# A change to a kernel

A Trainium2 kernel in Tile. Each change is traced through the code before it is run; then its result is given, and at the end why.

## The inputs

From the reference program:

~~~python
D_MODEL = 1024
BATCH = 1
SEQ = 1024
DEPTH = 1
DEC_BATCH = 1
DEC_SEQ = 32
PAST_LEN = 512
CHUNK = 64
Q_BLOCK = 128
EPS = 1e-6
GLA_HEADS = 4
GLA_DK = D_MODEL // 2 // GLA_HEADS
GLA_DV = D_MODEL // GLA_HEADS
GLA_KEY = GLA_HEADS * GLA_DK
GLA_VAL = GLA_HEADS * GLA_DV
GLA_RANK = 16
GLA_TAU = 16.0
DIFF_HEADS = 8
DIFF_HD = D_MODEL // (2 * DIFF_HEADS)
DIFF_VD = 2 * DIFF_HD
DIFF_QK = DIFF_HEADS * 2 * DIFF_HD
DIFF_VAL = DIFF_HEADS * DIFF_VD
ROT_DIM = DIFF_HD // 4
ROPE_THETA = 500000.0
IN_SIZES = (GLA_KEY, GLA_KEY, GLA_VAL, GLA_RANK, GLA_VAL,
            DIFF_QK, DIFF_QK, DIFF_VAL, DIFF_VAL,
            D_MODEL, D_MODEL)
IN_TOTAL = sum(IN_SIZES)
IN_SPLITS = tuple(int(s) for s in np.cumsum(IN_SIZES)[:-1])
kernel_name = 'hybrid_gla_diffattn_stream_step'
F32 = jnp.float32
_drawn_inputs = setup_inputs
def setup_inputs(seed: int = 0) -> dict:
    key = jax.random.key(seed)
    ks = jax.random.split(key, 20)
    n = jax.random.normal
    return {
        'x_prompt': n(ks[0], (BATCH, SEQ, D_MODEL), F32),
        'x_sample': n(ks[1], (DEC_BATCH, DEC_SEQ, D_MODEL), F32),
        'cache_diff_k': n(ks[2], (DEPTH, DEC_BATCH, PAST_LEN, DIFF_HEADS, DIFF_VD), F32),
        'cache_diff_v': n(ks[3], (DEPTH, DEC_BATCH, PAST_LEN, DIFF_HEADS, DIFF_VD), F32),
        'state_gla': n(ks[4], (DEPTH, DEC_BATCH, GLA_HEADS, GLA_DK, GLA_DV), F32),
        'pre_norm_g': 1.0 + 0.05 * n(ks[5], (DEPTH, D_MODEL), F32),
        'w_in': n(ks[6], (DEPTH, D_MODEL, IN_TOTAL), F32) * D_MODEL ** -0.5,
        'gla_w_a2': n(ks[7], (DEPTH, GLA_RANK, GLA_KEY), F32) * GLA_RANK ** -0.5,
        'gla_b_a': 0.1 * n(ks[8], (DEPTH, GLA_KEY), F32),
        'gla_norm_g': 1.0 + 0.05 * n(ks[9], (DEPTH, GLA_DV), F32),
        'diff_lambda_q1': 0.1 * n(ks[10], (DEPTH, DIFF_HD), F32),
        'diff_lambda_k1': 0.1 * n(ks[11], (DEPTH, DIFF_HD), F32),
        'diff_lambda_q2': 0.1 * n(ks[12], (DEPTH, DIFF_HD), F32),
        'diff_lambda_k2': 0.1 * n(ks[13], (DEPTH, DIFF_HD), F32),
        'diff_subln_g': 1.0 + 0.05 * n(ks[14], (DEPTH, DIFF_VD), F32),
        'w_proj_gla': n(ks[15], (DEPTH, GLA_VAL, D_MODEL), F32) * GLA_VAL ** -0.5,
        'w_proj_diff': n(ks[16], (DEPTH, DIFF_VAL, D_MODEL), F32) * DIFF_VAL ** -0.5,
        'w_out': n(ks[17], (DEPTH, D_MODEL, D_MODEL), F32) * D_MODEL ** -0.5,
        'post_norm_g': 1.0 + 0.05 * n(ks[18], (DEPTH, D_MODEL), F32),
    }
def setup_inputs(seed=0):
    import zlib
    import numpy as np
    out = dict(_drawn_inputs(seed))
    spreads = {}
    factors = {}
    for name, (base, spread) in spreads.items():
        noise = np.random.default_rng([zlib.crc32(name.encode()), seed]).standard_normal(out[name].shape)
        drawn = base * np.exp(spread * noise) if base else spread * noise
        out[name] = __import__('jax').numpy.asarray(drawn.astype(out[name].dtype))
    for name, factor in factors.items():
        out[name] = (out[name] * factor).astype(out[name].dtype)
    return out
~~~

## The kernel

This version passes the check below. Parts that the changes do not touch are left out, as marked.

~~~python
import math
from contextlib import ExitStack, nullcontext
import numpy as np
import concourse.bass as bass
import concourse.tile as tile
from concourse import mybir
from concourse._compat import with_exitstack
from concourse.masks import make_identity
F32 = mybir.dt.float32
F32R = mybir.dt.float32r
I32 = mybir.dt.int32
AF = mybir.ActivationFunctionType
ALU = mybir.AluOpType
AX = mybir.AxisListType
PSUM = bass.MemoryType.PSUM
DRAM = bass.MemoryType.DRAM
P = 128
NP = 1024
NS = 32
T = NP + NS
D = 1024
KT = D // P
PAST = 512
GH, GDV = 4, 256
DH, HD = 8, 64
NQ = NP // P
EPS = 1e-6
WC = 352
CHUNKS = [(c * WC, WC) for c in range(T // WC)]
TAU = 16.0
GATE_LIM = 60.0
LAM_INIT = 0.8 - 0.6 * math.exp(0.0)
LEVELS = [64, 32, 16, 8, 4, 2, 1]
BLK_GQ, BLK_GK, BLK_GG, BLK_DQ, BLK_DK, BLK_DG, BLK_MA, BLK_MB = 0, 4, 8, 16, 24, 32, 40, 48
BLK_PG, BLK_PD = 56, 64
GATES_GLA = [0, 1, 1, 1, 1]
GATES_DIFF = [2, 1, 1, 1, 1, 1, 1, 2, 2]
N = {"fin": 1, "rr": 3, "q": 2, "k": 4, "fill": 2, "first": 200, "evac": 1200, "lead": 2}
W = {
# ... lines 40 to 47 left out
    def __init__(self, banks):
        self.t = 0.0
        self.at = {}
        self.banks = {k: [0.0] * n for k, n in banks.items()}
        self.held = []
    def mark(self, event):
        self.at[event] = self.t
    def free(self, tag, latency):
        self.held.remove(tag)
        self.banks[tag].append(self.t + latency)
    def divide(self, banks):
        assert not self.held
        self.banks = {k: [self.t] * n for k, n in banks.items()}
    def _ready(self, step):
        _, needs, banks = step
        r = max([self.at.get(e, math.inf) + lat for e, lat in needs], default=0.0)
        for tag in set(banks):
            n = banks.count(tag)
            have = sorted(self.banks[tag])
            r = max(r, have[n - 1] if len(have) >= n else math.inf)
        return r
# ... lines 69 to 89 left out
    def _next(self, h):
        with h[2]():
            h[1] = next(h[0], None)
@with_exitstack
def hybrid_step_kernel(ctx: ExitStack, tc: tile.TileContext, a):
    nc = tc.nc
    mm = nc.tensor.matmul
    act = nc.scalar.activation
    ve = nc.vector
    dma = nc.sync.dma_start
    st = nc.sync.dma_start
    def pool(name, bufs=1, **kw):
        return tc.alloc_tile_pool(name=name, bufs=bufs, **kw)
    dram = ctx.enter_context(tc.tile_pool(name="dram", bufs=1, space=DRAM))
    cst = ctx.enter_context(tc.tile_pool(name="cst", bufs=1))
    xp = ctx.enter_context(tc.tile_pool(name="xp", bufs=1))
    BANKS = {"pj": (2, 512), "s": (2, 1024), "t": (1, 512), "o": (1, 512)}
    BANKS_GLA = {"pj": (3, 512), "s": (2, 512), "t": (1, 512), "o": (2, 512)}
    psum = {}
    def divide(banks):
        if psum:
            psum.pop("pool").release()
        psum["pool"] = tc.alloc_tile_pool(name="pp", bufs=1, space=PSUM, reuse_waits="tile")
        psum["banks"] = banks
    def bank_of(tag, name):
        n, width = psum["banks"][tag]
        return psum["pool"].tile([P, width], F32, tag=tag, bufs=n, name=name)
    def bank(name):
        return bank_of("pj", name)
    def dbank(name):
        return bank_of("s", name)
    def tbank(name):
        return bank_of("t", name)
    def obank(name):
        return bank_of("o", name)
    divide(BANKS)
    ident = cst.tile([P, P], F32, name="ident")
    make_identity(nc, ident)
    eps = cst.tile([P, 1], F32, name="eps")
    ve.memset(eps, EPS)
    mhalf = cst.tile([P, 4], F32, name="mhalf")
    nc.gpsimd.memset(mhalf, -0.5)
    def rsqrt_mean(s, w, n, cnt):
        ve.tensor_scalar(s[0:w, 0:n], s[0:w, 0:n], 1.0 / cnt, EPS, op0=ALU.mult, op1=ALU.add)
        nc.gpsimd.tensor_tensor(s[0:w, 0:n], s[0:w, 0:n], mhalf[0:w, 0:n], op=ALU.pow)
    one_h = cst.tile([P, P], F32, name="one_h")
    ve.memset(one_h, 1.0 / P)
    causal = cst.tile([P, P], F32, name="causal")
# ... lines 138 to 140 left out
    vecs = cst.tile([P, 40], F32, name="vecs")
    g_pre, b_gate, g_gla, g_sub = vecs[:, 0:8], vecs[:, 8:12], vecs[:, 12:14], vecs[:, 14:15]
    gvd = dram.tile([T, D], F32, name="gvd")
    ygd = dram.tile([KT, P, T], F32, name="ygd")
    ydd = dram.tile([KT, P, T], F32, name="ydd")
    thd = dram.tile([2, KT, P, T], F32, name="thd")
    ptd = dram.tile([KT, P, T], F32, name="ptd")
    msd = dram.tile([DH, NP], F32, name="msd")
    rsd = dram.tile([DH, NP], F32, name="rsd")
    def x_pair(name):
        return [xp.tile([P, n, 2, T], F32R, tag=f"x{n}", name=f"{name}{n}") for n in (6, 2)]
    X = x_pair("X")
    xs = [X[k // 6][:, k % 6] for k in range(KT)]
    wp = pool("wp", bufs=2)
    v1 = pool("v1")
    ssx = v1.tile([P, NQ + 1], F32, name="ssx")
    xrs = {}
    def norm_square(i):
        t0 = i * P
        w = P if i < NQ else NS
        xn = v1.tile([P, D], F32, tag="xn", bufs=2, name="xn")
        dma(xn[0:w], a["xn"][t0 : t0 + w, :])
        xr = v1.tile([P, KT, P], F32, tag="xr", bufs=2, name="xr")
        dma(xr[:, :, 0:w], a["xT"][i] if i < NQ else a["xTs"])
        if i == 0:
            dma(vecs, a["vecs"])
        s = ssx[0:w, i : i + 1]
        act(xn[0:w], xn[0:w], AF.Square, accum_out=s)
        rsqrt_mean(ssx[:, i : i + 1], w, 1, D)
        xrs[i] = xr
    def norm_scale(i):
        w = P if i < NQ else NS
        ps = tbank("ps_n")
        mm(ps[:, 0:w], ssx[0:w, i : i + 1].to_broadcast([w, P]), ident[0:w, 0:w], start=True, stop=True)
        return xrs[i], ps, i * P, w
    def norm_apply(xr, ps, t0, w, g):
        lo, n = (0, 6) if g == 0 else (6, 2)
        for k in range(lo, lo + n):
            ve.scalar_tensor_tensor(xr[:, k, 0:w], xr[:, k, 0:w], g_pre[:, k : k + 1], ps[:, 0:w],
                                    op0=ALU.mult, op1=ALU.mult)
        act(X[g][:, :, 0, t0 : t0 + w], xr[:, lo : lo + n, 0:w], AF.Copy)
    def norm_low(xr, ps, t0, w, g):
        lo, n = (0, 6) if g == 0 else (6, 2)
        ve.tensor_tensor(X[g][:, :, 1, t0 : t0 + w], xr[:, lo : lo + n, 0:w], X[g][:, :, 0, t0 : t0 + w].bitcast(F32),
                         op=ALU.subtract)
    def norm_tile(i):
        s = norm_scale(i)
        for step in (norm_apply, norm_low):
            for g in range(2):
                step(*s, g)
    def sample_pair(src, name):
        t = cst.tile([P, KT, 2 * NS], F32R, tag="pair", name=name)
        for k in range(KT):
            nc.gpsimd.tensor_copy(t[:, k, :].rearrange("p (s n) -> p s n", s=2), src[k][:, :, NP:T].bitcast(F32))
        return t
    def sample_mm(ps, pair, wh, wl):
        mm(ps[0:64], pair[:, 0, :], wh[:, 0, :], start=True, stop=False)
        for k in range(KT):
            mm(ps[0:32], pair[:, k, 0:NS], wl[:, k, :], start=False, stop=False)
        for k in range(1, KT):
            mm(ps[0:64], pair[:, k, :], wh[:, k, :], start=False, stop=(k == KT - 1))
    def value_weights(u):
        wr = v1.tile([P, KT, 512], F32, tag="wr", name="wr")
        wh = v1.tile([P, KT, 512], F32R, tag="wh", bufs=2, name="wh")
        wl = v1.tile([P, KT, 512], F32R, tag="wl", bufs=2, name="wl")
        for k in range(0, KT, 2):
            k2 = slice(k, k + 2)
            dma(wr[:, k2], a["wv"][u, :, k2])
            yield wh, wl
            act(wh[:, k2], wr[:, k2], AF.Copy)
            yield wh, wl
            ve.tensor_tensor(wl[:, k2], wr[:, k2], wh[:, k2].bitcast(F32), op=ALU.subtract)
            yield wh, wl
    def value_tile(u, i, ps):
        t0 = i * P
        dst = (gvd if u < 2 else a["newv"])[:, (u % 2) * 512 : (u % 2) * 512 + 512]
        vo = v1.tile([P, 512], F32, tag="vo", bufs=2, name="vo")
        if i < NQ:
            act(vo, ps, AF.Copy)
            st(dst[t0 : t0 + P, :], vo)
        else:
            act(vo[0:32], ps[32:64], AF.Copy)
            ve.tensor_tensor(vo[0:32], ps[0:32], vo[0:32], op=ALU.add)
            st(dst[NP:T, :], vo[0:32])
    def value_mm(i, wh, wl, meanwhile=lambda: None):
        ps = bank("ps_v")
        if i == NQ:
            sample_mm(ps, xsm, wh, wl)
            return ps
        t0 = i * P
        for k in range(KT):
            if k == 2:
                meanwhile()
            xk = xs[k]
            mm(ps, xk[:, 0, t0 : t0 + P], wh[:, k, :], start=(k == 0), stop=False)
            mm(ps, xk[:, 1, t0 : t0 + P], wh[:, k, :], start=False, stop=False)
            mm(ps, xk[:, 0, t0 : t0 + P], wl[:, k, :], start=False, stop=(k == KT - 1))
        return ps
    rp = pool("rp", side="right", reuse_waits="tile")
    gst = rp.tile([96, T], F32R, name="gst")
    a2s = rp.tile([96, 512], F32R, name="a2s")
    def gate_weights():
        nc.gpsimd.memset(gst.bitcast(F32), 0.0)
        nc.gpsimd.memset(a2s.bitcast(F32), 0.0)
        a2r = v1.tile([16, 512], F32, tag="xn", bufs=2, name="a2r")
        dma(a2r, a["wa2"])
        act(a2s[0:16], a2r, AF.Copy)
        act(a2s[32:48], a2r, AF.Copy)
        ve.tensor_tensor(a2s[64:80], a2r, a2s[0:16].bitcast(F32), op=ALU.subtract)
        wg_raw = v1.tile([P, KT, 16], F32, name="wg_raw")
        dma(wg_raw, a["wgr"])
        wgs = v1.tile([P, KT, 48], F32R, name="wgs")
        nc.gpsimd.memset(wgs.bitcast(F32), 0.0)
        act(wgs[:, :, 0:16], wg_raw, AF.Copy)
        ve.tensor_tensor(wgs[:, :, 32:48], wg_raw, wgs[:, :, 0:16].bitcast(F32), op=ALU.subtract)
        return wgs
    def gate_rank(wgs):
        for t0, n in CHUNKS:
            ps = bank("ps_gr")
            for k in range(KT):
                mm(ps[0:48, :n], wgs[:, k, :], xs[k][:, 0, t0 : t0 + n], start=(k == 0), stop=(k == KT - 1))
                if k < KT - 1:
                    mm(ps[0:16, :n], wgs[:, k, 0:16], xs[k][:, 1, t0 : t0 + n], start=False, stop=False)
                if k == KT - 2:
                    mm(ps[0:16, :n], wgs[:, k + 1, 0:16], xs[k + 1][:, 1, t0 : t0 + n], start=False, stop=False)
            g1 = v1.tile([16, WC], F32, tag="xr", bufs=2, name="g1")
            act(g1, ps[32:48, :n], AF.Copy)
            g2 = v1.tile([16, WC], F32, tag="xr", bufs=2, name="g2")
# ... lines 269 to 272 left out
    E = mybir.EngineType
    with tc.manual_schedule(engines={E.PE, E.Activation, E.DVE, E.Pool}):
        def warm(n):
            ps = obank("ps_warm")
            for _ in range(n):
                mm(ps[:, 0:P], one_h, one_h, start=True, stop=True)
# ... lines 279 to 283 left out
        def weights(n):
            for _ in range(n):
                wv = next(w0)
            return wv
# ... lines 288 to 296 left out
        wv = weights(3)
        ps = bank("ps_v")
        def first(p, ks):
            for k in ks:
                mm(ps, xs[k][:, p == 1, 0:P], wv[p == 2][:, k, :], start=(p == k == 0), stop=(p == 2 and k == KT - 1))
        first(0, range(6))
        first(1, range(6))
# ... lines 304 to 306 left out
        norm_apply(*s, 1)
        for p, ks in ((0, (6, 7)), (1, (6, 7)), (2, range(8))):
            first(p, ks)
        norm_low(*s, 0)
        norm_low(*s, 1)
        norm_square(2)
        w0 = value_weights(1)
        nxt = weights(1)
        for i in range(1, NQ + 1):
            value_tile(0, i - 1, ps)
            if i == NQ:
                xsm = sample_pair(xs, "xsm")
            def meanwhile():
                norm_tile(i + 1)
                if i < NQ - 1:
                    norm_square(i + 2)
                if i in (3, 4, 5, 6):
                    weights(3 if i < 6 else 2)
            ps = value_mm(i, *wv, meanwhile)
        value_tile(0, NQ, ps)
        wgs = gate_weights()
        gg_half = cst.tile([P, 2], F32, name="gg_half")
        ve.tensor_scalar(gg_half, g_gla, 0.5, None, op0=ALU.mult)
        gs_half = cst.tile([P, 1], F32, name="gs_half")
        ve.tensor_scalar(gs_half, g_sub, 0.5 * (1.0 - LAM_INIT), None, op0=ALU.mult)
        lv = cst.tile([P, 4, HD], F32, name="lv")
        dma(lv, a["lamv"].unsqueeze(0).to_broadcast([P, 4, HD]))
        lp = cst.tile([P, 2, HD], F32, name="lp")
        ve.tensor_tensor(lp, lv[:, 0:2, :], lv[:, 2:4, :], op=ALU.mult)
        ls = cst.tile([P, 2], F32, name="ls")
        ve.tensor_reduce(ls, lp, axis=AX.X, op=ALU.add)
        le = cst.tile([P, 2], F32, name="le")
        act(le, ls, AF.Exp)
        neglam = cst.tile([P, 1], F32, name="neglam")
        ve.tensor_tensor(neglam, le[:, 1:2], le[:, 0:1], op=ALU.subtract)
        ve.tensor_scalar(neglam, neglam, LAM_INIT, None, op0=ALU.subtract)
        coef = cst.tile([P, 1], F32, name="coef")
        ve.memset(coef, 1.0)
        for r in (32, 96):
            ve.tensor_copy(coef[r : r + 32], neglam[r : r + 32])
        wv = nxt
    for u in range(1, 4):
        nxt = list(value_weights(u + 1))[-1] if u < 3 else None
        for i in range(NQ + 1):
            value_tile(u, i, value_mm(i, *wv))
        wv = nxt
        if u == 1:
            gate_rank(wgs)
    v1.release()
    tp = pool("tp", side="right", reuse_waits="tile")
    divide(BANKS_GLA)
    S = Order({tag: n for tag, (n, _) in BANKS_GLA.items()})
    def odd(pl, k, n, **kw):
        return pl.tile([P, k * n + 32], F32R, **kw)[:, 16 : 16 + k * n].rearrange("p (k n) -> p k n", k=k)
    def wtile(b):
        wr = wp.tile([P, KT, P], F32, tag="wr", bufs=1, name="wr")
        dma(wr, a["w128"][b])
        wh = odd(wp, KT, P, tag="wh", name="wh")
        act(wh, wr, AF.Copy)
        wl = odd(wp, KT, P, tag="wl", name="wl")
        nc.gpsimd.tensor_tensor(wl, wr, wh.bitcast(F32), op=ALU.subtract)
        return wh, wl
    def proj(w, src, evac):
        wh, wl = w
        for t0, n in CHUNKS:
            ps = bank("ps_w")
            for k in range(KT):
                mm(ps[:, :n], wh[:, k, :], src[k][:, 0, t0 : t0 + n], start=(k == 0), stop=False)
                mm(ps[:, :n], wl[:, k, :], src[k][:, 0, t0 : t0 + n], start=False, stop=False)
                mm(ps[:, :n], wh[:, k, :], src[k][:, 1, t0 : t0 + n], start=False, stop=(k == KT - 1))
            evac(ps[:, :n], slice(t0, t0 + n))
    def fill(jobs, src):
        w = wtile(jobs[0][0])
        for ji, (b, event, begin, needs) in enumerate(jobs):
            wh, wl = w
            evac = done = None
            for t0, n in CHUNKS:
                ps = None
                for k in range(KT):
                    if k % N["fill"] == 0:
# ... lines 387 to 391 left out
                        if ps is None:
                            ps = bank("ps_w")
                    mm(ps[:, :n], wh[:, k, :], src[k][:, 0, t0 : t0 + n], start=(k == 0), stop=False)
                    mm(ps[:, :n], wl[:, k, :], src[k][:, 0, t0 : t0 + n], start=False, stop=False)
                    mm(ps[:, :n], wh[:, k, :], src[k][:, 1, t0 : t0 + n], start=False, stop=(k == KT - 1))
                with tc.high_priority(offset=N["evac"]):
# ... lines 398 to 400 left out
            S.mark(event)
    def silu_into(dst):
        def evac(ps, sl):
            act(dst[:, sl], ps, AF.Tanh, scale=0.5)
            ve.scalar_tensor_tensor(dst[:, sl], dst[:, sl], 1.0, ps, op0=ALU.add, op1=ALU.mult)
        return evac
    def gate_job(b, w, j):
        def begin():
            th = rp.tile([P, T], F32, tag="gate", name="gate")
            return (lambda ps, sl: act(th[:, sl], ps, AF.Tanh, scale=0.5)), (lambda: st(thd[w, j], th))
        return b, ("gate", w, j), begin, []
    gp = pool("gp", reuse_waits="tile")
    ones = gp.tile([P, P], F32, name="ones")
    ve.memset(ones, 1.0)
    gq, gk, gsg, gst8 = {}, {}, {}, {}
    def gla_job(b, h, store, name, scale, needs):
        def begin():
            store[h] = gp.tile([P, T], F32, tag=name, name=name)
            return (lambda ps, sl: act(store[h][:, sl], ps, AF.Copy, scale=scale)), (lambda: None)
        return b, (name, h), begin, needs
    def gla_silu_job(h, e):
        def begin():
            gsg[h, e] = tp.tile([P, T], F32, tag=f"sg{e}", name="sg")
            return silu_into(gsg[h, e]), (lambda: None)
        return BLK_GG + 2 * h + e, ("sg", h, e), begin, [(("gla", h - 1), 0.0)] if h else []
    def gla_prep(h):
        b = tp.tile([P, T], F32, tag="b", name="b")
        t1 = gp.tile([P, T], F32, tag="t1", name="t1")
        t2 = gp.tile([P, T], F32, tag="t2", name="t2")
# ... lines 430 to 440 left out
        ve.tensor_tensor(t2, t2, t1, op=ALU.subtract)
        for c0 in range(0, T, P):
            n = min(P, T - c0)
            ve.tensor_tensor_scan(b[:, c0 : c0 + n], ones[:, :n], t2[:, c0 : c0 + n], 0.0, op0=ALU.mult, op1=ALU.add)
        fm = gp.tile([P, 1], F32, tag="fm", name="fm")
        ve.tensor_reduce(fm, b, axis=AX.X, op=ALU.min)
# ... lines 447 to 449 left out
        f1 = gp.tile([1, 1], F32, tag="f1", name="f1")
        ve.tensor_reduce(f1, pf[0:1, 0:P], axis=AX.X, op=ALU.min)
        fl = gp.tile([1, 1], I32, tag="fl", name="fl")
        ve.tensor_scalar(fl, f1, -TAU * GATE_LIM, None, op0=ALU.is_lt)
        S.free("t", W["pf_t"])
        act(t1, b, AF.Exp, scale=1.0 / TAU)
# ... lines 456 to 459 left out
        qh = gp.tile([P, T], F32R, tag="qh", bufs=2, name="qh")
        ql = gp.tile([P, T], F32R, tag="ql", bufs=2, name="ql")
        kh = gp.tile([P, T], F32R, tag="kh", name="kh")
        kl = gp.tile([P, T], F32R, tag="kl", name="kl")
        ve.tensor_tensor(t1, q, t1, op=ALU.mult)
        act(qh, t1, AF.Copy)
        ve.tensor_tensor(ql, t1, qh.bitcast(F32), op=ALU.subtract)
        ve.tensor_tensor(t2, k, t2, op=ALU.mult)
        act(kh, t2, AF.Copy)
        ve.tensor_tensor(kl, t2, kh.bitcast(F32), op=ALU.subtract)
        S.mark(("qk", h))
        ar = gp.tile([P, 9, P], F32, tag="ar", name="ar")
        for c0 in (0, 4):
            yield 1.3, [(("qk", h), W["qk"])], ["t"]
            ps = tbank("ps_a")
            for c in range(c0, c0 + 4):
                sl = slice(c * P, c * P + P)
                o = ps[:, (c - c0) * P : (c - c0 + 1) * P]
                mm(o, kh[:, sl], qh[:, sl], start=True, stop=False)
                mm(o, kl[:, sl], qh[:, sl], start=False, stop=False)
                mm(o, kh[:, sl], ql[:, sl], start=False, stop=True)
            ve.tensor_tensor(ar[:, c0 : c0 + 4, :], ps.rearrange("p (c s) -> p c s", s=P),
                             causal.unsqueeze(1).to_broadcast([P, 4, P]), op=ALU.mult)
            S.free("t", W["a_t"])
        yield 0.1, [], ["t"]
        sl = slice(NP, T)
        ps = tbank("ps_as")
        mm(ps[0:NS, 0:NS], kh[:, sl], qh[:, sl], start=True, stop=False)
        mm(ps[0:NS, 0:NS], kl[:, sl], qh[:, sl], start=False, stop=False)
        mm(ps[0:NS, 0:NS], kh[:, sl], ql[:, sl], start=False, stop=True)
        ve.tensor_tensor(ar[0:NS, 8, 0:NS], ps[0:NS, 0:NS], causal[0:NS, 0:NS], op=ALU.mult)
        S.free("t", W["as_t"])
        S.mark(("a", h))
        gst8[h] = q, k, b, qh, ql, ar, fl
    def gla_exact(h):
        q, k, b, qh, ql, ar, fl = gst8[h]
        flag = nc.values_load(fl[0:1, 0:1], min_val=0, max_val=1)
        with tc.If(flag > 0):
            for li, half in enumerate(LEVELS + [0]):
                mask = gp.tile([P, P], F32, tag="sm", name="mask")
                dma(mask, a["masks"][li])
                if half:
                    blk = 2 * half
                    ncol = T if blk <= NS else NP
                    e1 = gp.tile([P, T], F32, tag="t1", name="e1")
                    e2 = gp.tile([P, T], F32, tag="t2", name="e2")
                    bv = b[:, :ncol].rearrange("p (c s) -> p c s", s=blk)
                    ref = bv[:, :, half - 1 : half].to_broadcast([P, ncol // blk, blk])
                    for dst, i0, i1, src in ((e1, bv, ref, q), (e2, ref, bv, k)):
                        dv = dst[:, :ncol].rearrange("p (c s) -> p c s", s=blk)
                        ve.tensor_tensor(dv, i0, i1, op=ALU.subtract)
                        ve.tensor_scalar(dst[:, :ncol], dst[:, :ncol], 0.0, None, op0=ALU.min)
                        act(dst[:, :ncol], dst[:, :ncol], AF.Exp, scale=1.0 / TAU)
                        ve.tensor_tensor(dst[:, :ncol], dst[:, :ncol], src[:, :ncol], op=ALU.mult)
                else:
                    e1, e2, ncol = q, k, T
                for c in range(9 if ncol == T else 8):
                    w = P if c < 8 else NS
                    ps = tbank("ps_e")
                    mm(ps[0:w, 0:w], e2[:, c * P : c * P + w], e1[:, c * P : c * P + w], start=True, stop=True)
                    if li == 0 or (c == 8 and half == NS // 2):
                        ve.tensor_tensor(ar[0:w, c, 0:w], ps[0:w, 0:w], mask[0:w, 0:w], op=ALU.mult)
                    else:
                        tm = gp.tile([P, P], F32, tag="sqj", name="tm")
                        ve.tensor_tensor(tm[0:w, 0:w], ps[0:w, 0:w], mask[0:w, 0:w], op=ALU.mult)
                        ve.tensor_tensor(ar[0:w, c, 0:w], ar[0:w, c, 0:w], tm[0:w, 0:w], op=ALU.add)
    def gla_head(h):
        q, k, b, qh, ql, ar, fl = gst8[h]
        ah = gp.tile([P, 9, P], F32R, tag="ah", name="ah")
        al = gp.tile([P, 9, P], F32R, tag="al", name="al")
        for r, c in ((P, slice(0, 8)), (NS, slice(8, 9))):
            w = P if r == P else NS
            act(ah[0:r, c, 0:w], ar[0:r, c, 0:w], AF.Copy)
            ve.tensor_tensor(al[0:r, c, 0:w], ar[0:r, c, 0:w], ah[0:r, c, 0:w].bitcast(F32), op=ALU.subtract)
        eb = gp.tile([P, 9], F32, tag="eb", name="eb")
        bv = b[:, 0:NP].rearrange("p (c s) -> p c s", s=P)
        act(eb[:, 0:8], bv[:, :, P - 1], AF.Exp, scale=1.0 / TAU)
        act(eb[:, 8:9], b[:, T - 1 : T], AF.Exp, scale=1.0 / TAU)
        ve.tensor_tensor(bv, bv[:, :, P - 1 : P].to_broadcast([P, 8, P]), bv, op=ALU.subtract)
        ve.tensor_tensor(b[:, NP:T], b[:, T - 1 : T].to_broadcast([P, NS]), b[:, NP:T], op=ALU.subtract)
        act(b, b, AF.Exp, scale=1.0 / TAU)
        ve.tensor_tensor(k, k, b, op=ALU.mult)
        kdh = odd(gp, 9, P, tag="kdh", name="kdh")
        kdl = odd(gp, 9, P, tag="kdl", name="kdl")
        S.mark(("kd", h))
        for c0, n, w in ((8, 1, NS), (0, 4, P), (4, 4, P)):
            yield 0.11 * n, [(("kd", h), W["kd"])], ["t"]
            ps = tbank("ps_kt")
            for c in range(c0, c0 + n):
                nc.tensor.transpose(ps[0:w, (c - c0) * P : (c - c0 + 1) * P], k[:, c * P : c * P + w], ident)
            pv = ps[0:w, 0 : n * P].rearrange("p (c s) -> p c s", s=P)
            act(kdh[0:w, c0 : c0 + n, :], pv, AF.Copy)
            ve.tensor_tensor(kdl[0:w, c0 : c0 + n, :], pv, kdh[0:w, c0 : c0 + n, :].bitcast(F32), op=ALU.subtract)
            S.free("t", W["kt_t"])
            S.mark(("kt", h, c0))
        vq = {}
        def load_v(pr):
            n, w = (2, P) if pr < 4 else (1, NS)
            vr = tp.tile([P, 2, GDV], F32, tag="vr", name="vr")
            vh = gp.tile([P, 2, GDV], F32R, tag="vh", bufs=2, name="vh")
            vl = gp.tile([P, 2, GDV], F32R, tag="vl", bufs=2, name="vl")
            dma(vr[0:w, 0:n, :], gvd[pr * 2 * P : pr * 2 * P + n * w, h * GDV : (h + 1) * GDV]
                .rearrange("(c p) e -> p c e", p=w))
            act(vh[0:w, 0:n], vr[0:w, 0:n], AF.Copy)
            nc.gpsimd.tensor_tensor(vl[0:w, 0:n], vr[0:w, 0:n], vh[0:w, 0:n].bitcast(F32), op=ALU.subtract)
            S.mark(("v", h, pr))
            vq[pr] = vh, vl
        load_v(4)
        for grp in (2, 0, 1):
            cs = range(grp * 4, grp * 4 + 4) if grp < 2 else range(8, 9)
            n, w = len(cs), P if grp < 2 else NS
            o_sb = tp.tile([P, 4, GDV], F32, tag="o", name="o_sb")
            ss = gp.tile([P, 4], F32, tag="ss", bufs=2, name="ss")
            if grp == 2:
                s_raw = gp.tile([P, GDV], F32, tag="s_raw", bufs=2, name="s_raw")
# ... lines 575 to 582 left out
            for c in cs:
# ... lines 584 to 595 left out
                s_raw = gp.tile([P, GDV], F32, tag="s_raw", bufs=2, name="s_new")
# ... lines 597 to 619 left out
                sqj = gp.tile([P, GDV], F32, tag="sqj", name="sqj")
# ... lines 621 to 627 left out
            for e in range(2):
# ... lines 629 to 632 left out
                yt = tp.tile([P, 512], F32, tag="yt", name="yt")
# ... lines 634 to 641 left out
    PE = {mybir.EngineType.PE}
    def prep_thread():
        for h in range(GH):
            if h:
                yield 0.0, [(("kd", h - 1), 0.0)], []
            yield from gla_prep(h)
            yield 0.4, [(("a", h), W["a"])], []
            gla_exact(h)
            S.mark(("if", h))
    def gla_thread():
        for h in range(GH):
            yield 0.0, [(("if", h), 0.0)], []
            yield from gla_head(h)
# ... lines 655 to 662 left out
    with tc.manual_schedule(engines=PE):
# ... lines 664 to 670 left out
    ct = dp.tile([P, T], F32, name="ct")
    dma(ct, a["ropec"])
    stb = dp.tile([P, T], F32, name="stb")
    dma(stb, a["ropes"])
    sw = dp.tile([P, T], F32, name="sw")
    nc.gpsimd.memset(sw, 0.0)
    for n, dt, tags in ((T, F32, ("rr",)), (NP, F32R, ("q00", "q10")), (NP, F32, ("p0", "p0", "p1")),
                        (NP + 32, F32R, ("vh", "vl")), (NQ * 256, F32R, ("ah", "al")),
                        (NP, F32R, ("k0", "k1", "kl0", "kl1", "q01", "q11"))):
        for tag in tags:
            dp.tile([P, n], dt, tag=tag, bufs=tags.count(tag), name="first")
    qsam, ksam, sgs = {}, {}, {}
    smp = tp.tile([P, 32, NS], F32, tag="b", name="smp")
# ... lines 684 to 686 left out
    def sam(n, h):
        return smp[:, 20 + 4 * n + h % 4, :]
    dqs, dks, dsg = {}, {}, {}
    def parts(n, cnt):
        return [slice(i * n // cnt, (i + 1) * n // cnt) for i in range(cnt)]
    SC = HD ** -0.5
    def rot_job(b, event, needs, split):
        def begin():
            r = dp.tile([P, T], F32, tag="rr", name="rr")
            def done():
                for m in range(2):
                    o = m * HD
                    dma(sw[o : o + 8], r[o + 8 : o + 16])
                    dma(sw[o + 8 : o + 16], r[o : o + 8])
                nc.gpsimd.tensor_tensor(sw, sw, stb, op=ALU.mult)
                for c in parts(T, N["rr"]):
                    ve.tensor_tensor(r[:, c], r[:, c], ct[:, c], op=ALU.mult)
                for c in parts(T, N["rr"]):
                    ve.tensor_tensor(r[:, c], r[:, c], sw[:, c], op=ALU.add)
                split(r)
            return (lambda ps, sl: act(r[:, sl], ps, AF.Copy)), done
        return b, event, begin, needs
    def split_q(h):
        def f(r):
            q0 = dp.tile([P, NP], F32R, tag=f"q0{h % 2}", name="q0")
            q1 = dp.tile([P, NP], F32R, tag=f"q1{h % 2}", name="q1")
# ... lines 713 to 723 left out
    def split_k(h):
        def f(r):
            st(a["newk"][h], r)
            k0 = dp.tile([P, NP], F32R, tag="k0", name="k0")
            k1 = dp.tile([P, NP], F32R, tag="k1", name="k1")
            kl0 = dp.tile([P, NP], F32R, tag="kl0", name="kl0")
            kl1 = dp.tile([P, NP], F32R, tag="kl1", name="kl1")
            for c in parts(NP, N["k"]):
                act(k0[0:64, c], r[0:64, c], AF.Copy)
                act(k1[64:128, c], r[64:128, c], AF.Copy)
                ve.tensor_tensor(kl0[0:64, c], r[0:64, c], k0[0:64, c].bitcast(F32), op=ALU.subtract)
                ve.tensor_tensor(kl1[64:128, c], r[64:128, c], k1[64:128, c].bitcast(F32), op=ALU.subtract)
            for t, src, dst in ((k0, 0, 64), (k1, 64, 0), (kl0, 0, 64), (kl1, 64, 0)):
                dma(t[dst : dst + 64].bitcast(F32), t[src : src + 64].bitcast(F32))
            ksam[h] = sam(1, h)
            act(ksam[h], r[:, NP:T], AF.Copy)
            dks[h] = (k0, k1), (kl0, kl1)
        return f
    def dgate_job(h):
        def begin():
            dsg[h] = tp.tile([P, T], F32, tag="sg0", name="sg")
            def done():
                sgs[h] = sam(2, h)
                nc.gpsimd.tensor_copy(sgs[h], dsg[h][:, NP:T])
            return silu_into(dsg[h]), done
        return BLK_DG + h, ("dg", h), begin, [(("fin", h - 1), 0.0)] if h else []
    def diff_fin(h, osb, sqo):
        for n0 in (0, 512):
            yield 0.86, [(("pv", h, 3), W["pv"])], ["o"]
            ps = obank("ps_m")
            mm(ps, one_h, sqo[:, n0 : n0 + 512], start=True, stop=True)
            act(sqo[0:1, n0 : n0 + 512], ps[0:1], AF.Copy)
            S.free("o", W["m_o"])
        st(msd[h : h + 1, :], sqo[0:1, :])
# ... lines 758 to 762 left out
    def diff_scores(h, i, out):
        w = (i + 1) * P
        qsl = slice(i * P, i * P + P)
        qs, (ks, kls) = dqs[h], dks[h]
        sm = dp.tile([P, 2], F32, tag="sm", bufs=2, name="sm")
        pt = []
        soft = W["sm"] + w * W["sm_w"]
        for m in range(2):
            cost = sum(max(0.11, min(512, w - n0) / 2200) for n0 in range(0, w, 512)) * 2
            yield cost, [(("dk", h), W["dk"]), (("dq", h), W["dq"])], ["s"]
            ps = dbank("ps_s")
            for n0 in range(0, w, 512):
                n = min(512, w - n0)
                mm(ps[:, n0 : n0 + n], qs[m][:, qsl], ks[m][:, n0 : n0 + n], start=True, stop=False)
                mm(ps[:, n0 : n0 + n], qs[m][:, qsl], kls[m][:, n0 : n0 + n], start=False, stop=True)
            ve.memset(ps[0:64, w - 64 : w], -1e30)
            nm = dp.tile([P, 1], F32, tag=f"nm{m}", bufs=2, name="nm")
            ve.tensor_reduce(nm, ps[:, 0:w], axis=AX.X, op=ALU.max, negate=True)
            p = dp.tile([P, NP], F32, tag=f"p{m}", bufs=2 - m, name="p")
            act(p[:, 0:w], ps[:, 0:w], AF.Exp, bias=nm, accum_out=sm[:, m : m + 1])
# ... lines 783 to 785 left out
        ve.tensor_scalar(pt[1][:, 0:w], pt[1][:, 0:w], sm[:, 1:2], neglam, op0=ALU.mult, op1=ALU.mult)
        ve.scalar_tensor_tensor(pt[0][:, 0:w], pt[0][:, 0:w], sm[:, 0:1], pt[1][:, 0:w], op0=ALU.mult, op1=ALU.add)
        S.mark(("p", h, i))
        if i == NQ - 1:
            S.mark(("qk", h))
        out[i] = pt[0], soft + W["p"] + w * W["p_w"]
    def diff_main():
        fin = None
        for h in range(DH):
# ... lines 795 to 799 left out
            vr = tp.tile([P, NQ, P], F32, tag="sg1", name="vr")
            dma(vr, a["newv"][0:NP, h * P : h * P + P].rearrange("(c p) e -> p c e", p=P))
            vh = odd(dp, NQ, P, tag="vh", name="vh")
            vl = odd(dp, NQ, P, tag="vl", name="vl")
            act(vh, vr, AF.Copy)
            nc.gpsimd.tensor_tensor(vl, vr, vh.bitcast(F32), op=ALU.subtract)
            S.mark(("dv", h))
            osb = tp.tile([P, NP], F32, tag="o", name="osb")
            sqo = rp.tile([P, NP], F32, tag="gst", name="sqo")
            for i in range(NQ):
                g = i // 2
                if i + 1 < NQ:
                    yield from diff_scores(h, i + 1, att)
                p, lat = att.pop(i)
                if i % 2 == 0:
                    ah = dp.tile([P, NQ, 256], F32R, tag="ah", name="ah")
                    al = dp.tile([P, NQ, 256], F32R, tag="al", name="al")
                dsl = slice((i % 2) * P, (i % 2) * P + P)
                for j0 in range(0, i + 1, 4):
                    nj = min(4, i + 1 - j0)
                    yield 0.11 * nj, [(("p", h, i), lat)], ["t"]
                    ps = tbank("ps_t")
# ... lines 822 to 844 left out
    def sample_thread():
        w = PAST + NS
        def ctile(h, shape, name):
            return (tp, rp)[h % 2].tile(shape, F32, tag=("vr", "a2s")[h % 2], name=name)
        def load_k(h):
            kc = ctile(h, [P, PAST], "kc")
            dma(kc, a["cachek"][h])
            S.mark(("kc", h))
            return kc
        def load_v(h):
            vcs = ctile(h, [P, 4, P], "vcs")
            dma(vcs, a["cachev"][:, h * P : h * P + P].rearrange("(c p) e -> p c e", p=P))
            dma(vsm[0:NS, h % 2], a["newv"][NP:T, h * P : h * P + P])
            S.mark(("sv", h))
            return vcs
        for h0 in range(0, DH, 2):
# ... lines 861 to 877 left out
            nm = tp.tile([P, 1], F32, tag="nm", name="nm")
            ve.tensor_reduce(nm, ps[:, 0:w], axis=AX.X, op=ALU.max, negate=True)
            p = tp.tile([P, w], F32, tag="yt", name="p")
            sm = tp.tile([P, 1], F32, tag="sm", name="sm")
            act(p, ps[:, 0:w], AF.Exp, bias=nm, accum_out=sm)
            S.free("s", W["ss_s"])
            r1 = tp.tile([P, 1], F32, tag="r1", name="r1")
# ... lines 885 to 898 left out
            os_ = tp.tile([64, P], F32, tag="yt", name="os_")
# ... lines 900 to 908 left out
            ss = tp.tile([64, 1], F32, tag="ss", name="ss")
# ... lines 910 to 934 left out
    with tc.manual_schedule(engines=PE):
# ... lines 936 to 940 left out
    ytiles = [yp.tile([P, 2, T], F32R, tag=f"y{k}", name=f"y{k}") for k in range(KT)]
    lp_ = pool("ldp", reuse_waits="tile")
    def ld(name):
        return lp_.tile([P, T], F32, tag="ld", bufs=3, name=name)
    def load_split(src, dst, stage, scale=lambda k, r: None):
        for k in range(KT):
            r = stage(k)
            dma(r, src[k])
            scale(k, r)
            y = dst[k]
            act(y[:, 0, :], r, AF.Copy)
            ve.tensor_tensor(y[:, 1, :], r, y[:, 0, :].bitcast(F32), op=ALU.subtract)
    load_split(ygd, ytiles, lambda k: ld("ygr"))
    tha = {}
    def load_tha(j):
        if j < KT:
            tha[j] = ld("tha")
            dma(tha[j], thd[0, j])
    def pg_evac(j):
        def evac(ps, sl):
            ve.scalar_tensor_tensor(tha[j][:, sl], tha[j][:, sl], 1.0, ps, op0=ALU.add, op1=ALU.mult)
        return evac
# ... lines 963 to 986 left out
        yield from fill([pg_job(j) for j in range(2, KT)], ytiles)
    def pg_job(j):
        def begin():
            def done():
                st(ptd[j], tha[j])
                load_tha(j + 2)
            return pg_evac(j), done
        return BLK_PG + j, ("pg", j), begin, []
    with tc.manual_schedule(engines=PE):
        S.run(left + [[pg_first(), None, nullcontext]])
    tp.release()
    rp.release()
    cp = pool("cp", side="right", reuse_waits="tile")
    gpost = cp.tile([P, D], F32, name="gpost")
    dma(gpost, a["gpost"].to_broadcast([P, D]))
    Y = x_pair("Y")
    yd = [Y[k // 6][:, k % 6] for k in range(KT)]
    rs = cp.tile([DH, NP], F32, tag="cwh", name="rs")
    dma(rs, msd)
    act(rs, rs, AF.Ln, bias=eps[0:DH])
    act(rs, rs, AF.Exp, scale=-0.5)
    st(rsd, rs)
    rsb = {}
    def scale(k, r):
        if k % 2 == 0:
            rsb[0] = cp.tile([P, 2, NP], F32, tag="cwh", name="rsb")
            dma(rsb[0], rsd[k : k + 2, :].unsqueeze(0).to_broadcast([P, 2, NP]))
        ve.tensor_tensor(r[:, 0:NP], r[:, 0:NP], rsb[0][:, k % 2], op=ALU.mult)
    load_split(ydd, yd, lambda k: cp.tile([P, T], F32, tag=("cwr", "cwl")[k % 2], name="ydr"), scale)
    mg = []
    for j in range(KT):
        th = ld("thb")
        dma(th, thd[1, j])
        pt = ld("ptl")
        dma(pt, ptd[j])
        y = yp.tile([P, 2, T], F32R, tag=f"y{j}", name=f"m{j}")
        def evac(ps, sl, th=th, pt=pt, y=y):
            ve.scalar_tensor_tensor(th[:, sl], th[:, sl], 1.0, ps, op0=ALU.add, op1=ALU.mult)
            ve.tensor_tensor(pt[:, sl], pt[:, sl], th[:, sl], op=ALU.add)
            act(y[:, 0, sl], pt[:, sl], AF.Copy, scale=0.5)
            ve.scalar_tensor_tensor(y[:, 1, sl], pt[:, sl], 0.5, y[:, 0, sl].bitcast(F32), op0=ALU.mult, op1=ALU.subtract)
        proj(wtile(BLK_PD + j), yd, evac)
        mg.append(y)
    mgs = sample_pair(mg, "mgs")
    C = xp.tile([P, 6, 2 * T], F32R, tag="x6", name="C")
    cw = []
    for u in range(4):
        wr = cp.tile([P, KT, 256], F32, tag="cwr", name="cwr")
        dma(wr, a["wout"][u])
        if u == 0:
            wh = cp.tile([P, KT, 256], F32R, tag="cwh", name="cwh")
            wl = cp.tile([P, KT, 256], F32R, tag="cwl", name="cwl")
        else:
            wh, wl = (C[:, n, 16 : 16 + KT * 256].rearrange("p (k n) -> p k n", k=KT) for n in (2 * u - 2, 2 * u - 1))
        for k in range(0, KT, 2):
            k2 = slice(k, k + 2)
            act(wh[:, k2], wr[:, k2], AF.Copy)
            ve.tensor_tensor(wl[:, k2], wr[:, k2], wh[:, k2].bitcast(F32), op=ALU.subtract)
        cw.append((wh, wl))
    lp_.release()
    op = pool("op", reuse_waits="tile")
    oga = xp.tile([P, 4, D], F32, tag="x2", name="oga")
    og = [oga[:, n] for n in range(4)]
    og += [op.tile([P, D], F32, name=f"ogb{n}") for n in range(1)]
    ogw = [wp.tile([P, D], F32, tag=t, name=f"ogw{t}{n}") for t in ("wh", "wl") for n in range(2)]
    og += ogw
    ssq = op.tile([P, 9, 4], F32, name="ssq")
    for u in range(4):
        wh, wl = cw[u]
        csl = slice(u * 256, u * 256 + 256)
        for i in range(NQ + 1):
            t0 = i * P
            w = P if i < NQ else NS
            ps = (bank, dbank)[i % 2]("ps_c")[:, 0:256]
            if i < NQ:
                for k in range(KT):
                    mm(ps, mg[k][:, 0, t0 : t0 + P], wh[:, k, :], start=(k == 0), stop=False)
                    mm(ps, mg[k][:, 1, t0 : t0 + P], wh[:, k, :], start=False, stop=False)
                    mm(ps, mg[k][:, 0, t0 : t0 + P], wl[:, k, :], start=False, stop=(k == KT - 1))
                src = ps
            else:
                sample_mm(ps, mgs, wh, wl)
                tl = op.tile([NS, 256], F32, tag="tl", name="tl")
                act(tl, ps[32:64], AF.Copy)
                ve.tensor_tensor(tl, ps[0:32], tl, op=ALU.add)
                src = tl
            sqj = op.tile([P, 256], F32, tag="sqj", name="sqj")
            act(sqj[0:w], src[0:w], AF.Square, accum_out=ssq[0:w, i, u : u + 1])
            ve.tensor_tensor(og[i][0:w, csl], src[0:w], gpost[0:w, csl], op=ALU.mult)
            if u == 3:
                xn = op.tile([P, D], F32, tag="xn", bufs=3, name="xn")
                dma(xn[0:w], a["xn"][t0 : t0 + w, :])
                s1 = op.tile([P, 1], F32, tag="s1", bufs=2, name="s1")
                ve.tensor_reduce(s1[0:w], ssq[0:w, i, :], axis=AX.X, op=ALU.add)
                rsqrt_mean(s1, w, 1, D)
                for half in (slice(0, 512), slice(512, D)):
                    ve.scalar_tensor_tensor(og[i][0:w, half], og[i][0:w, half], s1[0:w], xn[0:w, half],
                                            op0=ALU.mult, op1=ALU.add)
                    st(a["y"][t0 : t0 + w, half], og[i][0:w, half])
    op.release()
    yp.release()
    cp.release()
    wp.release()
    psum.pop("pool").release()
_IN_OFF = np.cumsum([0, 512, 512, 1024, 16, 1024, 1024, 1024, 1024, 1024, 1024, 1024])
def _blocks(w, width):
    n = w.shape[1] // width
    return w.reshape(KT, P, n, width).transpose(2, 1, 0, 3)
def _shape_constants():
    half = 8
    f = np.float32
    inv = (f(500000.0) ** (-np.arange(0, 16, 2, dtype=f) / f(16))).astype(f)
# ... lines 1099 to 1102 left out
    for m in range(2):
        o = m * HD
        c[o : o + half] = c[o + half : o + 16] = np.cos(ang)
        s[o : o + half] = -np.sin(ang)
        s[o + half : o + 16] = np.sin(ang)
    i = np.arange(P)
    masks = []
    for h in LEVELS:
        same = (i[:, None] // (2 * h)) == (i[None, :] // (2 * h))
# ... lines 1112 to 1116 left out
def kernel(**inputs):
# ... lines 1118 to 1122 left out
    gq, gk, gv, gr, gg, dq, dk, dv, dg, ma, mb = [w[:, _IN_OFF[i] : _IN_OFF[i + 1]] for i in range(11)]
# ... lines 1124 to 1151 left out
    aps = {k: nc.dram_tensor(k, v.shape, mybir.dt.from_np(v.dtype), kind="ExternalInput").ap() for k, v in arrays.items()}
    for k, s in outs.items():
        aps[k] = nc.dram_tensor(k, s, F32, kind="ExternalOutput").ap()
# ... lines 1155 to 1161 left out
~~~

## The check

Each version is built for the chip and then run in the instruction-level simulator with its race detector on. The run must end, and the outputs must be finite and agree with the reference within bounds. A version can fail by a data race, a semaphore race, a deadlock, NaN or inf, wrong values, a read of memory that it has not written, or a refusal by the build. The simulator fills memory that was never written with NaN and refuses most reads of bytes that still belong to an earlier tile. Tile gives a tile its slot at its first write; tiles of one tag take their slots in the order in which the code first writes them, while other ready work may be reordered; a deadlock over slots is found when the kernel is built.

## Change 1, to the kernel above

~~~diff
--- before.py
+++ after.py
@@ -773,7 +773,8 @@
             ps = dbank("ps_s")
             for n0 in range(0, w, 512):
                 n = min(512, w - n0)
-                mm(ps[:, n0 : n0 + n], qs[m][:, qsl], ks[m][:, n0 : n0 + n], start=True, stop=False)
+                mm(ps[:, n0 : n0 + n], qs[m][0:64, qsl], ks[m][0:64, n0 : n0 + n], start=True, stop=False, tile_position=(0, 0))
+                mm(ps[:, n0 : n0 + n], qs[m][64:128, qsl], ks[m][64:128, n0 : n0 + n], start=False, stop=False, tile_position=(64, 0))
                 mm(ps[:, n0 : n0 + n], qs[m][:, qsl], kls[m][:, n0 : n0 + n], start=False, stop=True)
             ve.memset(ps[0:64, w - 64 : w], -1e30)
             nm = dp.tile([P, 1], F32, tag=f"nm{m}", bufs=2, name="nm")
~~~

### Trace

1. Hunk 1, the only one, in `diff_scores`: the K=128 matmul `qs[m][:, qsl]` × `ks[m][:, n0 : n0 + n]` becomes two K=64 matmuls. One reads partitions 0:64 with `tile_position=(0, 0)` and `start=True`, the other reads partitions 64:128 with `tile_position=(64, 0)` and `start=False`. Both write `ps[:, n0 : n0 + n]` of the PSUM tile with tag "s". The `kls` matmul with `stop=True` follows unchanged. No tile, tag or semaphore is added.

2. Which banks are written? `dbank("ps_s")` takes its width from `psum["banks"]["s"]`. For i = 7, w = 1024 columns are addressed, so the width is the 1024 of `BANKS`: [128, 1024] fp32, 4 KiB per partition, two banks.
 - i = 0: w = 128; n0 = 0, n = 128, columns 0:128, first bank.
 - i = 4: w = 640; (0, 512) in the first bank, then (512, 128) in the second.
 - i = 7: w = 1024; (0, 512), then (512, 512).
 Each output stays inside one bank. In every trip both new matmuls name the same bank, the same columns and all 128 output partitions, since M is the 128 columns of `qsl`.

3. Are the operands legal? The Trainium skill, "TensorE: Matmul & The Clock Gate", states that the tile position's row must match the start partition of `lhsT` and `rhs`, and its column the output's start partition. First matmul: operands at 0, output at 0, position (0, 0). Second: operands at 64, output at 0, position (64, 0). Both match. The operands are F32R tiles in SBUF, shapes [64, 128] and [64, n]. How the builder treats F32R on a 64-row tile is not printed, and nothing is claimed about it.

4. Are the bytes written before they are read? `split_k` writes `k0[0:64, c]` and `k1[64:128, c]` by `act`. The loop `dma(t[dst : dst + 64].bitcast(F32), t[src : src + 64].bitcast(F32))` fills the other halves: k0 into 64:128, k1 into 0:64. The two new reads together cover exactly the bytes of the removed read, so no read moves. The writers of `q0` and `q1` are in the part of `split_q` that is left out; the unchanged `kls` matmul reads all 128 partitions of the same `qs[m][:, qsl]`.

5. Is the sum the same if the writes land one after another? `start=True` on the first matmul clears the written-bits of the bank on all four quadrants, overwrites columns n0 : n0 + n and sets their bits. The second adds rows 64:128 of the contraction, and the third adds the `kls` term. Rows 0:64 plus rows 64:128 equal the old 128-row contraction. The `start=True` at n0 = 512 falls in the second bank and leaves the first bank's bits alone. In serial execution the arithmetic is unchanged apart from fp32 rounding order.

6. Do the writes land one after another? The neighbours on TensorE are now A (array rows 0–63) followed directly by B (rows 64–127). The TensorE page says that matmuls start and end in program order, but also that matmuls in distinct row groups run concurrently, starting about 4 ns apart. Program order of start and end therefore does not separate A's PSUM writes from B's. At n = 128 each streams 128 columns, so the two overlap almost wholly, and B accumulates onto columns that A is overwriting.

7. Is that overlap allowed? The Trainium skill, "PSUM — Partial Sum Buffer", states that different row tiles cannot access one bank at the same time and that software must synchronise them. It reports that two TensorE writes from different row tiles of one tiling mode into one bank × quadrant raise the collision error at 4 or more fp32 columns. Here both are 64-row tiles, n ≥ 128, and all four quadrants are shared.

8. Does a line order them? No wait stands between A and B. Tile serialises same-bank accesses of two different engines, but gives two TensorE instructions queue order only, which is not enough across row tiles; giving each row tile its own PSUM tile would avoid the conflict. A and B share the tile `ps`. `tc.manual_schedule(engines=PE)` fixes issue order, which step 6 showed to be insufficient. The conflict stands.

9. Remaining places. `ve.memset(ps[0:64, w - 64 : w], -1e30)`, the `tensor_reduce` into `nm` and the `act(... AF.Exp ...)` run on other engines and are ordered by Tile after the matmuls. `cost` enters only the ordering model `S`. The count of "s" slots taken per `yield` is still one, so no slot cycle is introduced.

10. Weighing. Positions, shapes, written bytes and serial arithmetic hold. The pair A, B writes one bank × quadrant from two row tiles with nothing but queue order between them, in every trip and on every schedule. It is first met in the first call of `diff_scores` with m = 0, n0 = 0. The forecast is a PSUM bank conflict, reported as a data race, ahead of any wrong value.

Verdict before the run: it fails with a data race (chance of passing: 10 in 100).

### Result

The version failed with a data race.

~~~text
PsumBankConflict: PSUM bank conflict (core 0): PE WRITE(ps_s_6939) and the earlier PE WRITE(ps_s_6939) both use PSUM bank 3, partitions 0-31, and nothing orders them: the earlier instruction is PE instruction #3205 and engine PE is only synchronized with PE instructions through #3180. PSUM collision: two Tensor Engine matmuls from different row tiles (stationary operands at SBUF partitions 0 and 64, tiling mode 64x128) write the same PSUM bank quadrant (partitions 0-127 and 0-127) without ordering. The PE array runs different row tiles of one tiling mode concurrently; on trn2 this is NRT error 1004 (PSUM_COLLISION) at 4 or more fp32 columns per matmul and silently wrong sums at 1-2 columns.
Prior Instruction I-6940 :  PE Matmult wait:S[Activation_49]>=407 out=[dt.float32@ps_s_6939_set:[[1024, 128], [1, 128]]] in=[dt.float32r@k0_6794_set:[[1024, 64], [1, 128]], dt.float32r@q0_6600_set:[[1024, 64], [1, 128]]] start_tensor_calc=True stop_tensor_calc=False tile_size=(64, 128) tile_position=(0, 0)  update:S[PE_49]++1
Current Instruction I-6941 :  PE Matmult wait:S[DMAHW3_49]>=432 out=[dt.float32@ps_s_6939_set:[[1024, 128], [1, 128]]] in=[dt.float32r@k0_6794_set+65536:[[1024, 64], [1, 128]], dt.float32r@q0_6600_set+65536:[[1024, 64], [1, 128]]] start_tensor_calc=False stop_tensor_calc=False tile_size=(64, 128) tile_position=(64, 0)  update:S[PE_49]++1
~~~

## Trying a fix

Step 8 of the trace found this fault. I-6940 at `tile_position=(0, 0)` and I-6941 at `(64, 0)` write `ps_s_6939`, bank 3. The latter waits only on `DMAHW3_49`, so PE is synchronised with itself only through #3180, short of #3205. A completion wait between the two is needed.

~~~diff
--- before.py
+++ after.py
@@ -772,11 +772,12 @@
             yield cost, [(("dk", h), W["dk"]), (("dq", h), W["dq"])], ["s"]
             ps = dbank("ps_s")
+            nm = dp.tile([P, 1], F32, tag=f"nm{m}", bufs=2, name="nm")
             for n0 in range(0, w, 512):
                 n = min(512, w - n0)
                 mm(ps[:, n0 : n0 + n], qs[m][0:64, qsl], ks[m][0:64, n0 : n0 + n], start=True, stop=False, tile_position=(0, 0))
+                ve.tensor_copy(nm, ps[:, n0 : n0 + 1])
                 mm(ps[:, n0 : n0 + n], qs[m][64:128, qsl], ks[m][64:128, n0 : n0 + n], start=False, stop=False, tile_position=(64, 0))
                 mm(ps[:, n0 : n0 + n], qs[m][:, qsl], kls[m][:, n0 : n0 + n], start=False, stop=True)
             ve.memset(ps[0:64, w - 64 : w], -1e30)
-            nm = dp.tile([P, 1], F32, tag=f"nm{m}", bufs=2, name="nm")
             ve.tensor_reduce(nm, ps[:, 0:w], axis=AX.X, op=ALU.max, negate=True)
             p = dp.tile([P, NP], F32, tag=f"p{m}", bufs=2 - m, name="p")
~~~

The copy reads a column that the first matmul wrote and the second overwrites, so Tile makes VectorE wait for the first and TensorE wait for the copy. `tensor_reduce` overwrites `nm` before the `Exp` reads it, so values stand. No slot or bank is added. The earlier first write of `nm` waits only for an older `Exp`, which needs no later matmul. The main risk is a check that objects to a read inside an open accumulation group. Chance of passing: 82 in 100.

The patched version stopped with an error in the simulator.

~~~text
RuntimeError: Attempt to read from psum tensor ps_s_6939 but that data is in the middle of an accumulation group. 
~~~

### A second try, on top of the first

The first cause is not contradicted; the first patch fell short. The simulator refuses a read of `ps_s_6939` in the middle of an accumulation group. The new `ve.tensor_copy(nm, ps[:, n0 : n0 + 1])` stood after the matmul with `start=True, stop=False`; only the third matmul, on `kls`, has `stop=True`. At i = 0 the copy therefore read column 0 of an open group. The wait is still needed, so its read has to follow a closed group. The matmul on rows 0:64 becomes a group of its own and its n columns are copied to `p`. The matmul on rows 64:128 opens a second group, which `kls` closes. One addition over w columns joins the halves before the mask. `p` serves because `Exp` overwrites it later, so no new SBUF is taken.

~~~diff
--- before.py
+++ after.py
@@ -772,14 +772,15 @@
             yield cost, [(("dk", h), W["dk"]), (("dq", h), W["dq"])], ["s"]
             ps = dbank("ps_s")
-            nm = dp.tile([P, 1], F32, tag=f"nm{m}", bufs=2, name="nm")
+            p = dp.tile([P, NP], F32, tag=f"p{m}", bufs=2 - m, name="p")
             for n0 in range(0, w, 512):
                 n = min(512, w - n0)
-                mm(ps[:, n0 : n0 + n], qs[m][0:64, qsl], ks[m][0:64, n0 : n0 + n], start=True, stop=False, tile_position=(0, 0))
-                ve.tensor_copy(nm, ps[:, n0 : n0 + 1])
-                mm(ps[:, n0 : n0 + n], qs[m][64:128, qsl], ks[m][64:128, n0 : n0 + n], start=False, stop=False, tile_position=(64, 0))
+                mm(ps[:, n0 : n0 + n], qs[m][0:64, qsl], ks[m][0:64, n0 : n0 + n], start=True, stop=True, tile_position=(0, 0))
+                ve.tensor_copy(p[:, n0 : n0 + n], ps[:, n0 : n0 + n])
+                mm(ps[:, n0 : n0 + n], qs[m][64:128, qsl], ks[m][64:128, n0 : n0 + n], start=True, stop=False, tile_position=(64, 0))
                 mm(ps[:, n0 : n0 + n], qs[m][:, qsl], kls[m][:, n0 : n0 + n], start=False, stop=True)
+            ve.tensor_tensor(ps[:, 0:w], ps[:, 0:w], p[:, 0:w], op=ALU.add)
             ve.memset(ps[0:64, w - 64 : w], -1e30)
+            nm = dp.tile([P, 1], F32, tag=f"nm{m}", bufs=2, name="nm")
             ve.tensor_reduce(nm, ps[:, 0:w], axis=AX.X, op=ALU.max, negate=True)
-            p = dp.tile([P, NP], F32, tag=f"p{m}", bufs=2 - m, name="p")
             act(p[:, 0:w], ps[:, 0:w], AF.Exp, bias=nm, accum_out=sm[:, m : m + 1])
             S.free("s", soft + W["sm_s"])
~~~

The copy now reads a closed group and still makes the second row tile wait for the first. The addition has one PSUM input, and `Exp` replaces `p` afterwards, so the scores keep their value apart from rounding. The new risk is that TensorE now waits for a slot of `p`. Row i + 1 needs the slot of row i - 1, whose transposes come earlier in the printed loop, so no cycle appears; left-out lines at a change of head could still differ. Chance of passing: 84 in 100.

The patched version passed the check.

The run confirms that copying a closed group and adding in fp32 passes the check; the patched version was not run on a chip. It cures the fault, giving up the row tiles' overlap and TensorE's accumulation of the two halves. The first try calls a wait "needed": separate PSUM tiles, as in step 8, would also do. It also says that the second matmul "overwrites" the copied column; with `start=False` it adds to it, and that write has to wait for the copy all the same. "Row i + 1 needs the slot of row i - 1" holds for `p0`; `p1` has one slot, row i's. The forecast on slots guesses at left-out lines, as it says.

## Why change 1 failed

The rule comes from the Trainium skill, "PSUM — Partial Sum Buffer": different row tiles of one tiling mode must not write one bank × quadrant at the same time. Before the change, both matmuls spanned all 128 array rows, so queue order protected them.

The first patch met a second rule: the simulator refuses a read inside an open accumulation group, though the same page says that hardware allows a synchronised one.

A chip would be harmed too (not run): the page gives error 1004 at these widths.

The trace in hindsight. Steps 6 to 8 decided it and hold. The message confirms step 2's 1024-column tile and 128-column first trip. It settles step 3's open doubt: the build accepted F32R on a 64×128 tile. Step 4 rested on the left-out writers of `q0` and `q1` and said so; step 10's first call of `diff_scores` likely sits in left-out lines of `diff_main`. Step 5's three-matmul sum in PSUM was never run to the output check: the patched version closes a group after rows 0:64 and adds that part afterwards.

To carry over. When a change splits a matmul's contraction into row tiles (different first values in `tile_position`), check whether two of them write the same PSUM bank × quadrant with only TensorE queue order between them. Matching positions and a correct serial sum do not close that check.
